# A change to a kernel

A Trainium2 kernel in Tile for eight cores. Each change is traced through the code before it is run; then its result is given, and at the end why.

## The inputs

From the reference program:

~~~python
D_MODEL = 2048
BATCH = 1
SEQ = 256
DEPTH = 1
CHUNK = 64
N_META = 16
EPS = 1e-6
D_SC = D_MODEL
SC_KERNEL = 3
MB_EXPAND = 2
D_INNER = MB_EXPAND * D_MODEL
MB_HEADDIM = 64
MB_HEADS = D_INNER // MB_HEADDIM
MB_GROUPS = 8
MB_STATE = 128
MB_CONV = 4
D_BC = MB_GROUPS * MB_STATE
D_XBC = D_INNER + 2 * D_BC
N_BRANCH = 2
D_FF = 5504
FFN_KERNEL = 3
IN_SIZES = (D_SC, D_SC, D_SC, D_INNER, D_XBC, MB_HEADS, N_BRANCH * D_MODEL)
D_IN_PROJ = 3 * D_SC + D_INNER + D_XBC + MB_HEADS + N_BRANCH * D_MODEL
kernel_name = "hybrid_shortconv_ssd_gated_block"
_drawn_inputs = setup_float32
def setup_float32(seed: int = 0) -> dict:
    key = jax.random.key(0)
    ks = jax.random.split(key, 24)
    f32 = jnp.float32
    nrm = lambda k, shape, s: jax.random.normal(k, shape, f32) * s
    x = nrm(ks[0], (BATCH, SEQ, D_MODEL), 1.0)
    meta_tokens = nrm(ks[1], (N_META, D_MODEL), 1.0)
    norm1_g = 1.0 + nrm(ks[2], (DEPTH, D_MODEL), 0.05)
    w_in = nrm(ks[3], (DEPTH, D_MODEL, D_IN_PROJ), D_MODEL ** -0.5)
    b_gate = nrm(ks[4], (DEPTH, N_BRANCH * D_MODEL), 0.1)
    sc_conv_w = nrm(ks[5], (DEPTH, SC_KERNEL, D_SC), SC_KERNEL ** -0.5)
    mb_conv_w = nrm(ks[6], (DEPTH, MB_CONV, D_XBC), MB_CONV ** -0.5)
    mb_conv_b = nrm(ks[7], (DEPTH, D_XBC), 0.01)
    dt0 = jnp.exp(jax.random.uniform(ks[8], (DEPTH, MB_HEADS), f32)
                  * (math.log(0.1) - math.log(0.001)) + math.log(0.001))
    dt_bias = dt0 + jnp.log(-jnp.expm1(-dt0))
    a_log = jnp.log(jax.random.uniform(ks[9], (DEPTH, MB_HEADS), f32, 1.0, 16.0))
    d_skip = 1.0 + nrm(ks[10], (DEPTH, MB_HEADS), 0.1)
    mb_norm_g = 1.0 + nrm(ks[11], (DEPTH, D_INNER), 0.05)
    w_a = nrm(ks[12], (DEPTH, D_SC, D_MODEL), D_SC ** -0.5)
    w_m = nrm(ks[13], (DEPTH, D_INNER, D_MODEL), D_INNER ** -0.5)
    w_o = nrm(ks[14], (DEPTH, D_MODEL, D_MODEL), D_MODEL ** -0.5)
    norm2_g = 1.0 + nrm(ks[15], (DEPTH, D_MODEL), 0.05)
    w_up = nrm(ks[16], (DEPTH, D_MODEL, 2 * D_FF), D_MODEL ** -0.5)
    ffn_conv_w = nrm(ks[17], (DEPTH, FFN_KERNEL, D_FF), FFN_KERNEL ** -0.5)
    ffn_conv_b = nrm(ks[18], (DEPTH, D_FF), 0.01)
    w_down = nrm(ks[19], (DEPTH, D_FF, D_MODEL), D_FF ** -0.5)
    normf_g = 1.0 + nrm(ks[20], (D_MODEL,), 0.05)
    return {"x": x, "meta_tokens": meta_tokens, "norm1_g": norm1_g, "w_in": w_in,
            "b_gate": b_gate, "sc_conv_w": sc_conv_w, "mb_conv_w": mb_conv_w,
            "mb_conv_b": mb_conv_b, "dt_bias": dt_bias, "a_log": a_log, "d_skip": d_skip,
            "mb_norm_g": mb_norm_g, "w_a": w_a, "w_m": w_m, "w_o": w_o, "norm2_g": norm2_g,
            "w_up": w_up, "ffn_conv_w": ffn_conv_w, "ffn_conv_b": ffn_conv_b,
            "w_down": w_down, "normf_g": normf_g}
def setup_float32(seed=0):
    import zlib
    import numpy as np
    out = dict(_drawn_inputs(seed))
    spreads = {}
    factors = {'mb_conv_b': 8.0, 'ffn_conv_b': 8.0}
    for name, (base, spread) in spreads.items():
        noise = np.random.default_rng([zlib.crc32(name.encode()), seed]).standard_normal(out[name].shape)
        drawn = base * np.exp(spread * noise) if base else spread * noise
        out[name] = __import__('jax').numpy.asarray(drawn.astype(out[name].dtype))
    for name, factor in factors.items():
        out[name] = (out[name] * factor).astype(out[name].dtype)
    return out
def setup_inputs():
    return {k: jnp.asarray(v).astype(jnp.bfloat16) for k, v in setup_float32(0).items()}
~~~

## The kernel

This version passes the check below.

~~~python
from contextlib import ExitStack
import concourse.bass as bass
from concourse import mybir
from concourse.masks import make_identity
C8 = ("core_a", "core_b", "hbm")
BF = mybir.dt.bfloat16
F32 = mybir.dt.float32
I32 = mybir.dt.int32
AL = mybir.AluOpType
AF = mybir.ActivationFunctionType
GROUPS = [list(range(8))]
EPS = 1e-6
D = 2048
KT = 16
def input_shard_spec():
    return {
        "w_a": (None, None, C8),
        "w_m": (None, None, C8),
        "w_o": (None, C8, None),
        "w_down": (None, C8, None),
        "sc_conv_w": (None, None, C8),
        "ffn_conv_w": (None, None, C8),
        "ffn_conv_b": (None, C8),
        "dt_bias": (None, C8),
        "a_log": (None, C8),
        "d_skip": (None, C8),
        "mb_norm_g": (None, C8),
    }
def kernel(tc, ins, outs):
    nc = tc.nc
    out = outs[0]
    V, S, P, T = nc.vector, nc.scalar, nc.gpsimd, nc.tensor
    es = ExitStack()
    with es:
        wp = es.enter_context(tc.sbuf_pool(name="wp", bufs=1))
        cp = es.enter_context(tc.sbuf_pool(name="cp", bufs=1))
        tp = es.enter_context(tc.sbuf_pool(name="tp", bufs=2))
        dp = es.enter_context(tc.tile_pool(name="dp", bufs=1, space=bass.MemoryType.DRAM))
        pp = es.enter_context(tc.psum_pool(name="pp", bufs=4))
        def acc():
            return pp.tile([128, 512], F32, name="acc", tag="acc", bufs=4)
        def tps(shape, dtype):
            return pp.tile(shape, dtype, name="tps", tag="tps", bufs=2)
        def tf(shape=(128, 288)):
            return tp.tile(list(shape), F32, name="tf", tag="tf", bufs=4)
        def tb(shape=(128, 288)):
            return tp.tile(list(shape), BF, name="tb", tag="tb", bufs=6)
        def yacc():
            return pp.tile([128, 512], F32, name="yps", tag="yps", bufs=2)
        def rsqrt(dst, x, t):
            V.tensor_scalar(dst.bitcast(I32), x.bitcast(I32), -0.5, 1597463007.0, AL.mult, AL.add)
            for _ in range(2):
                V.tensor_tensor(t, dst, dst, AL.mult)
                V.scalar_tensor_tensor(t, x, -0.5, t, AL.mult, AL.mult)
                V.scalar_tensor_tensor(dst, t, 1.5, dst, AL.add, AL.mult)
        def xchg(dst, src, stream, **kw):
            with tc.collective(replica_groups=GROUPS, shared_outs=[dst], sems=1, stream=stream) as cc:
                (recv,) = cc.sems
                inc = cc.remote_dma_broadcast_einops(dst, src, remote_sem=recv, **kw)
                cc.wait_inc(recv, inc, acquire=[dst])
        def bcast(dst, src, pat, stream):
            xchg(dst, src, stream, repeat=pat)
        def a2a(dst, src, pat, stream):
            xchg(dst, src, stream, rearrange=pat)
        def rsc(dst, src, stream, pat, **kw):
            with tc.collective(replica_groups=GROUPS, shared_outs=[dst], shared_ins=[src], sems=1, stream=stream) as cc:
                (recv,) = cc.sems
                inc = cc.remote_dma_broadcast_einops(dst, src, remote_sem=recv, reduce=pat, op=AL.add, **kw)
                cc.wait_inc(recv, inc, acquire=[dst], acquire_for_writing=[src])
        def kload(t, src, k0, k1, step):
            for q in range(k0, k1, step):
                nc.sync.dma_start(out=t[:, q:q + step, :], in_=src[:, q:q + step, :])
        def wtile(shape, name, off):
            return wp.tile(shape, BF, name=name, offset=off)
        EO = 93184
        xt = wtile([128, 2, D], "xt", EO)
        mt = wtile([16, D], "mt", EO + 8192)
        mq = wtile([16, D], "mq", 84992)
        sqa = wtile([128, D], "sqa", EO + 12288)
        nc.sync.dma_start(out=mt[:], in_=ins["meta_tokens"][:, :])
        def xload(b):
            for h in range(2):
                nc.sync.dma_start(out=xt[:, b, h * 1024:(h + 1) * 1024],
                                  in_=ins["x"][0, b * 128:(b + 1) * 128, h * 1024:(h + 1) * 1024])
        xload(0)
        r1 = cp.tile([128, 128], BF, name="r1")
        r2 = cp.tile([128, 128], BF, name="r2")
        V.memset(r1[:], 0.0)
        g1r = cp.tile([16, 128], BF, name="g1r")
        S.dma_start(out=g1r[:], in_=ins["norm1_g"][0].rearrange("(k p) -> k p", p=128))
        ident = cp.tile([128, 128], BF, name="ident")
        make_identity(nc, ident[:])
        epst = cp.tile([128, 1], F32, name="epst")
        V.memset(epst[:], EPS)
        dum = cp.tile([128, 1], F32, name="dum")
        S.activation(dum[:], epst[:], AF.Sqrt)
        ones = cp.tile([128, 128], BF, name="ones")
        V.memset(ones[:], 1.0)
        wdum = acc()
        for i in range(20):
            T.matmul(wdum[:, 0:128], ones[:], ones[:], start=True, stop=True)
        pid_s = nc.sync.partition_id()
        pid_g = nc.gpsimd.partition_id()
        mw, mb = ins["mb_conv_w"], ins["mb_conv_b"]
        P.dma_start(out=r1[24:28, :], in_=mb[0, bass.ds(pid_g * 512, 512)].rearrange("(j p) -> j p", p=128))
        for i in range(2):
            P.dma_start(out=r1[16 + 4 * i:20 + 4 * i, :], in_=mw[0, :, bass.ds(pid_g * 128 + 4096 + 1024 * i, 128)])
            P.dma_start(out=r1[28 + i:29 + i, :], in_=mb[0:1, bass.ds(pid_g * 128 + 4096 + 1024 * i, 128)])
        P.dma_start(out=r1[32:38, :], in_=ins["sc_conv_w"][0].rearrange("k (j p) -> (k j) p", p=128))
        P.dma_start(out=r1[38:42, :], in_=ins["mb_norm_g"][0].rearrange("(j p) -> j p", p=128))
        d8 = cp.tile([8, 3], BF, name="d8")
        for i, n in enumerate(("dt_bias", "a_log", "d_skip")):
            P.dma_start(out=d8[:, i:i + 1], in_=ins[n][0].rearrange("(h o) -> h o", o=1))
        wv = ins["w_in"][0].rearrange("(k p) c -> p k c", p=128)
        wxs = wtile([128, 16, 512], "wxs", 0)
        kload(wxs, wv[:, :, bass.ds(pid_s * 512 + 10240, 512)], 0, 8, 2)
        xload(1)
        kload(wxs, wv[:, :, bass.ds(pid_s * 512 + 10240, 512)], 8, 16, 2)
        def wload(name, off, n, col):
            t = wtile([128, 16, n], name, off)
            kload(t, wv[:, :, bass.ds(pid_s * n + col, n)], 0, 16, 4 if n == 256 else 8)
            return t
        for k in range(4):
            nc.sync.dma_start(out=r1[4 * k:4 * k + 4, :], in_=mw[0, k, bass.ds(pid_s * 512, 512)].rearrange("(j p) -> j p", p=128))
        wdt = wload("wdt", 40960, 8, 16384)
        wB = wload("wB", 44032, 128, 14336)
        wz = [wtile([128, 16, 256], "wz%d" % i, 52224 + 8192 * i) for i in range(2)]
        wvz = wv[:, :, bass.ds(pid_s * 512 + 6144, 512)]
        kload(wz[0], wvz[:, :, 0:256], 0, 16, 4)
        wC = wload("wC", 48128, 128, 15360)
        kload(wz[1], wvz[:, :, 256:512], 0, 16, 4)
        wc = wload("wc", 16384, 256, 2048)
        wh = wload("wh", 24576, 256, 4096)
        wb = wload("wb", 32768, 256, 0)
        wga = wload("wga", 68608, 256, 16448)
        wgm = wload("wgm", 76800, 256, 18496)
        ss = cp.tile([128, 24], F32, name="ss")
        rs = cp.tile([128, 4], F32, name="rs")
        xnT = wtile([128, 16, 272], "xnT", 136512)
        p1 = cp.tile([128, 58], F32, name="p1")
        V.memset(ss[:], 1.0)
        def sq_a(src, n, c, lo, hi):
            S.activation(sqa[0:n, lo:hi], src[:, lo:hi], AF.Square, accum_out=ss[0:n, c:c + 1])
        def sq_v(src, n, c, lo, hi):
            V.scalar_tensor_tensor(sqa[0:n, lo:hi], src[:, lo:hi], 1.0, src[:, lo:hi], AL.mult, AL.mult,
                                   accum_out=ss[0:n, c:c + 1])
        dgx = cp.tile([128, 2, 128], BF, name="dgx")
        def xtrans(b):
            for i, (k0, k1) in enumerate(((0, 4), (4, 7), (7, 11), (11, 14), (14, 16))):
                n = k1 - k0
                px = tps([128, 512], F32) if i in (2, 3) else yacc()
                px = px[:, 0:128 * n].rearrange("p (k t) -> p k t", t=128)
                for k in range(k0, k1):
                    T.matmul(px[:, k - k0, :], xt[:, b, k * 128:(k + 1) * 128], dgx[:, b, :], start=True, stop=True)
                dst = xnT[:, :, 16 + 128 * b:144 + 128 * b]
                if i % 2 == 1:
                    for k in range(k0, k1):
                        S.activation(dst[:, k], px[:, k - k0, :], AF.Copy, scale=p1[:, k:k + 1])
                else:
                    V.tensor_tensor(dst[:, k0:k1], px, p1[:, k0:k1].unsqueeze(2).to_broadcast([128, n, 128]), AL.mult)
        x0, x1 = xt[:, 0, :], xt[:, 1, :]
        ET = mybir.EngineType
        d8f = cp.tile([8, 4], F32, name="d8f")
        def root_s(i, c):
            S.activation(rs[:, i:i + 1], ss[:, c + 4:c + 5], AF.Sqrt, bias=epst[:], scale=1.0 / D)
        def root_v(i):
            V.reciprocal(rs[:, i:i + 1], rs[:, i:i + 1])
        def xdiag(b):
            V.tensor_scalar(dgx[:, b, :], ident[:], rs[:, 2 * b:2 * b + 1], None, AL.mult)
        def dummies(n):
            for i in range(n):
                T.matmul(wdum[:, 0:128], ones[:], ones[:], start=True, stop=True)
        with tc.manual_schedule(engines={ET.PE, ET.Activation, ET.DVE}):
            sq_a(mt[:], 16, 8, 0, 1024)
            V.scalar_tensor_tensor(mq[:, 0:1024], mt[:, 1024:2048], 1.0, mt[:, 1024:2048], AL.mult, AL.mult,
                                   accum_out=ss[0:16, 9:10])
            pg1 = tps([128, 16], BF)
            T.transpose(pg1[:], g1r[:], ident[0:16, 0:16])
            V.tensor_copy(p1[:, 0:16], pg1[:])
            V.tensor_reduce(ss[:, 12:13], ss[:, 8:10], mybir.AxisListType.X, AL.add)
            sq_a(x0, 128, 0, 0, 576)
            sq_v(x0, 128, 1, 576, 1024)
            root_s(1, 8)
            sq_a(x0, 128, 2, 1600, 2048)
            sq_v(x0, 128, 3, 1024, 1600)
            root_v(1)
            dg = cp.tile([16, 16], BF, name="dg")
            V.tensor_scalar(dg[:], ident[0:16, 0:16], rs[0:16, 1:2], None, AL.mult)
            V.tensor_reduce(ss[:, 4:5], ss[:, 0:4], mybir.AxisListType.X, AL.add)
            dummies(22)
            pm = tps([128, 16, 16], F32)
            for k in range(16):
                T.matmul(pm[:, k, :], mt[:, k * 128:(k + 1) * 128], dg[:], start=True, stop=True)
            root_s(0, 0)
            root_v(0)
            dummies(4)
            xdiag(0)
            V.tensor_tensor(xnT[:, :, 0:16], pm[:], p1[:, 0:16].unsqueeze(2).to_broadcast([128, 16, 16]), AL.mult)
            xtrans(0)
            sq_a(x1, 128, 16, 0, 512)
            sq_v(x1, 128, 17, 512, 1024)
            sq_a(x1, 128, 18, 1024, 1536)
            sq_v(x1, 128, 19, 1536, 2048)
            V.tensor_reduce(ss[:, 20:21], ss[:, 16:20], mybir.AxisListType.X, AL.add)
            root_s(2, 16)
            root_v(2)
            xdiag(1)
            pxs = [acc() for _ in range(4)]
            def xs_part(lo, hi, k0, k1):
                for k in range(k0, k1):
                    for j in range(4):
                        T.matmul(pxs[j][:, lo:hi], wxs[:, k, j * 128:(j + 1) * 128], xnT[:, k, lo:hi],
                                 start=k == 0, stop=k == 15)
            xs_part(0, 144, 0, 11)
            xtrans(1)
            xs_part(0, 144, 11, 16)
            pdt = tps([128, 512], F32)
            for k in range(16):
                g = 32 * (k % 4)
                T.matmul(pdt[g:g + 8, 0:272], wdt[:, k, :], xnT[:, k, :], start=k < 4, stop=k >= 12,
                         tile_position=(0, g))
            pt = tps([128, 128], BF)
            T.transpose(pt[:], r1[:], ident[:])
            V.tensor_copy(p1[:, 16:46], pt[:, 0:30])
            V.tensor_copy(p1[:, 48:58], pt[:, 32:42])
            xs_part(144, 272, 0, 4)
            for j in range(4):
                for k in range(4, 16):
                    T.matmul(pxs[j][:, 144:272], wxs[:, k, j * 128:(j + 1) * 128], xnT[:, k, 144:272],
                             start=False, stop=k == 15)
            V.memset(d8f[:], 0.0)
            identf = cp.tile([8, 8], F32, name="identf")
            V.tensor_copy(identf[:], ident[0:8, 0:8])
            blk = cp.tile([128, 8, 16], F32, name="blk")
            sel8 = cp.tile([128, 8], BF, name="sel8")
            V.tensor_tensor(sel8[:], ident[:, 0:8], ident[:, 32:40], AL.add)
            V.tensor_tensor(sel8[:], sel8[:], ident[:, 64:72], AL.add)
            t16 = cp.tile([128, 16], F32, name="t16")
            V.tensor_reduce(t16[:], ident[:].rearrange("p (c i) -> p i c", i=16), mybir.AxisListType.X, AL.add)
            selc = cp.tile([128, 8, 128], BF, name="selc")
            P.memset(selc[:], 0.0)
            sd = selc[:, 0, 0:16]
            sd = bass.AP(sd.tensor, sd.offset, [sd.ap[0], (144, 8), (1, 16)])
            V.tensor_copy(sd, t16[:].unsqueeze(1).to_broadcast([128, 8, 16]))
            V.tensor_copy(blk[:], t16[:].unsqueeze(1).to_broadcast([128, 8, 16]))
        spl = cp.tile([128, 272], BF, name="spl")
        P.memset(spl[:], 0.0)
        cmask = cp.tile([128, 272], BF, name="cmask")
        P.memset(cmask[:], 1.0)
        for o2, n in ((0, 128), (128, 128), (256, 16)):
            P.affine_select(out=cmask[:, o2:o2 + n], in_=cmask[:, o2:o2 + n], pattern=[[1, n]], compare_op=AL.is_ge, fill=0.0,
                            base=0, channel_multiplier=-1)
        sel = cp.tile([128, 8, 128], BF, name="sel")
        P.tensor_copy(sel[:], sel8[:].unsqueeze(2).to_broadcast([128, 8, 128]))
        xsT = cp.tile([128, 4, 272], BF, name="xsT")
        bct = cp.tile([128, 2, 272], BF, name="bct")
        def conv_silu(ps, dst, wi, wstep, bi):
            a = tf()
            S.activation(a[:, 0:272], ps, AF.Copy, scale=p1[:, wi + 3 * wstep:wi + 3 * wstep + 1])
            for k in (2, 1, 0):
                d = 3 - k
                V.scalar_tensor_tensor(a[:, d:272], ps[:, 0:272 - d], p1[:, wi + k * wstep:wi + k * wstep + 1], a[:, d:272],
                                       AL.mult, AL.add)
            S.activation(dst, a[:, 0:272], AF.Silu, bias=cbias[:, bi - 40:bi - 39])
        V.tensor_copy(d8f[:, 0:3], d8[:])
        S.activation(d8f[:, 3:4], d8f[:, 1:2], AF.Exp)
        dv = cp.tile([8, 272], F32, name="dv")
        du = cp.tile([8, 272], F32, name="du")
        dtT = cp.tile([8, 272], F32, name="dtT")
        acT = cp.tile([8, 272], F32, name="acT")
        one8 = cp.tile([8, 272], F32, name="one8")
        V.memset(one8[:], 1.0)
        V.tensor_scalar(dv[:], pdt[0:8, 0:272], d8f[:, 0:1], None, AL.add)
        for g in (32, 64, 96):
            V.tensor_tensor(dv[:], pdt[g:g + 8, 0:272], dv[:], AL.add)
        V.scalar_tensor_tensor(du[:], dv[:], -1.0, dv[:], AL.mult, AL.min)
        S.activation(du[:], du[:], AF.Exp)
        S.activation(du[:], du[:], AF.Ln, bias=1.0)
        cbias = cp.tile([128, 6], F32, name="cbias")
        S.activation(cbias[0:8, 0:6], du[:, 0:6], AF.Copy)
        S.activation(cbias[:], p1[:, 40:46], AF.Copy)
        V.scalar_tensor_tensor(dtT[:], dv[:], 0.0, du[:], AL.max, AL.add)
        V.tensor_scalar(dv[:], dtT[:], d8f[:, 3:4], -1.0, AL.mult, AL.mult)
        V.tensor_tensor_scan(acT[:], one8[:], dv[:], 0.0, AL.mult, AL.add)
        P.tensor_copy(spl[0:8, :], acT[:])
        P.tensor_tensor(du[:], acT[:], spl[0:8, :], AL.subtract)
        P.tensor_copy(spl[32:40, :], du[:])
        spm = cp.tile([8, 272], BF, name="spm")
        P.tensor_copy(spm[:], du[:])
        P.tensor_tensor(du[:], du[:], spm[:], AL.subtract)
        P.tensor_copy(spl[64:72, :], du[:])
        P.tensor_copy(r2[0:1, 0:1], spl[64:65, 0:1])
        P.memset(r2[:], 0.0)
        P.dma_start(out=r2[0:16, :], in_=ins["norm2_g"][0].rearrange("(k p) -> k p", p=128))
        for i in range(2):
            P.dma_start(out=r2[16 + 2 * i:18 + 2 * i, :],
                        in_=ins["b_gate"][0, bass.ds(pid_g * 256 + 2048 * i, 256)].rearrange("(j p) -> j p", p=128))
        fw, fb = ins["ffn_conv_w"], ins["ffn_conv_b"]
        for k in range(3):
            P.dma_start(out=r2[24 + 6 * k:29 + 6 * k, :], in_=fw[0, k, 0:640].rearrange("(j p) -> j p", p=128))
            P.dma_start(out=r2[29 + 6 * k:30 + 6 * k, 0:48], in_=fw[0, k:k + 1, 640:688])
        P.dma_start(out=r2[42:47, :], in_=fb[0, 0:640].rearrange("(j p) -> j p", p=128))
        P.dma_start(out=r2[47:48, 0:48], in_=fb[0:1, 640:688])
        halo = dp.tile([8, 2, D], BF, name="halo")
        P.dma_start(out=halo[0], in_=ins["meta_tokens"][14:16, :])
        P.dma_start(out=halo[1:8], in_=ins["x"][0, 0:112, :].rearrange("(s i) d -> s i d", i=16)[:, 14:16, :])
        gfr = cp.tile([8, 256], BF, name="gfr")
        P.dma_start(out=gfr[:], in_=ins["normf_g"].rearrange("(c f) -> c f", c=8))
        gsel = cp.tile([8, 8, 16], BF, name="gsel")
        P.tensor_copy(gsel[:], ident[0:8, 0:8].unsqueeze(2).to_broadcast([8, 8, 16]))
        xrT = cp.tile([128, 2, 16, 18], BF, name="xrT")
        xrs = []
        for b in range(2):
            xr = wp.tile([18, D], BF, name="xr%d" % b, offset=119040 + 4608 * b)
            P.tensor_copy(xr[0:1, 0:1], spl[64:65, 0:1])
            if b == 0:
                P.dma_start(out=xr[0:2, :], in_=halo[bass.ds(pid_g, 1)].rearrange("o i d -> (o i) d"))
                P.dma_start(out=xr[2:18, :], in_=ins["x"][0, bass.ds(pid_g * 16, 16), :])
            else:
                P.dma_start(out=xr[:], in_=ins["x"][0, bass.ds(pid_g * 16 + 126, 18), :])
            xrs.append(xr)
        for j in range(4):
            conv_silu(pxs[j][:, 0:272], xsT[:, j, :], 16 + j, 4, 40 + j)
        def proj(w, c0, lo, hi=272, ps=None):
            ps = ps or acc()
            for k in range(16):
                T.matmul(ps[:, 0:hi - lo], w[:, k, c0:c0 + 128], xnT[:, k, lo:hi], start=k == 0, stop=k == 15)
            return ps
        def xdt_prep():
            xdt = cp.tile([128, 3, 512], BF, name="xdt")
            pn01, pn2 = tps([128, 2, 512], BF), tps([128, 512], BF)
            for c in range(3):
                n = 128 if c < 2 else 16
                pn = pn01[:, c, :] if c < 2 else pn2[0:16]
                for j in range(4):
                    T.transpose(pn[:, j * 128:(j + 1) * 128], xsT[:, j, c * 128:c * 128 + n], ident[:])
                V.tensor_tensor(xdt[0:n, c, :].rearrange("p (h q) -> p h q", q=64), pn.rearrange("p (h q) -> p h q", q=64),
                                dts[c][0:n].unsqueeze(2).to_broadcast([n, 8, 64]), AL.mult)
            return xdt
        def prep():
            r8 = cp.tile([8, 64], F32, name="r8")
            V.memset(r8[:], 1.0)
            V.tensor_scalar(r8[:], r8[:], d8f[:, 2:3], None, AL.mult)
            pst = tps([128, 64], F32)
            pd8 = pst[0:64, 48:56]
            T.transpose(pd8, r8[:], identf[:])
            dsk = cp.tile([128, 4], F32, name="dsk")
            for i in range(2):
                V.tensor_copy(dsk[64 * i:64 * i + 64, :], pd8.rearrange("p (j t) -> p t j", t=2)[:, i, :])
            sc = cp.tile([128, 6, 8], F32, name="sc")
            V.memset(sc[:], 0.0)
            for i, src in enumerate((dtT, acT)):
                for c in range(2):
                    T.transpose(pst[:, 8 * (2 * i + c):8 * (2 * i + c) + 8], src[:, c * 128:(c + 1) * 128], identf[:])
                T.transpose(pst[0:16, 32 + 8 * i:40 + 8 * i], src[:, 256:272], identf[:])
            V.tensor_copy(sc[:, 0:4, :], pst[:, 0:32].rearrange("p (c h) -> p c h", h=8))
            V.tensor_copy(sc[0:16, 4:6, :], pst[0:16, 32:48].rearrange("p (c h) -> p c h", h=8))
            dts = [sc[:, 0, :], sc[:, 1, :], sc[:, 4, :]]
            nac = cp.tile([128, 6, 8], F32, name="nac")
            V.tensor_scalar(nac[:], sc[:], -1.0, None, AL.mult)
            nacs = [nac[:, 2, :], nac[:, 3, :], nac[:, 5, :]]
            return dts, nacs, dsk
        zz = cp.tile([128, 4, 258], BF, name="zz")
        with tc.manual_schedule(engines={ET.PE}):
            for i, w in enumerate((wB, wC)):
                ps = proj(w, 0, 0, ps=yacc())
                conv_silu(ps[:, 0:272], bct[:, i, :], 32 + 4 * i, 1, 44 + i)
                for j in range(2):
                    pz = proj(wz[i], j * 128, 14)
                    S.activation(zz[:, 2 * i + j, :], pz[:, 0:258], AF.Silu)
                    if (i, j) == (1, 0):
                        xdt = xdt_prep()
                if i == 0:
                    dts, nacs, dsk = prep()
        ya = cp.tile([128, 2, 258], BF, name="ya")
        def projg(w, c0, lo):
            ps = acc()
            for k in range(16):
                T.matmul(ps[:, 0:272 - lo], w[:, k, c0:c0 + 128], xnT[:, k, lo:272], start=k == 0, stop=k == 15)
                yield
            return ps
        def sconv():
            for j in range(2):
                pc = yield from projg(wc, j * 128, 12)
                csb = tb()
                S.activation(csb[:, 0:260], pc[:, 0:260], AF.Copy)
                ph = yield from projg(wh, j * 128, 12)
                u = tb()
                V.tensor_tensor(u[:, 0:260], ph[:, 0:260], csb[:, 0:260], AL.mult)
                cv = tf()
                S.activation(cv[:, 0:258], u[:, 2:260], AF.Copy, scale=p1[:, 52 + j:53 + j])
                V.scalar_tensor_tensor(cv[:, 0:258], u[:, 1:259], p1[:, 50 + j:51 + j], cv[:, 0:258], AL.mult, AL.add)
                V.scalar_tensor_tensor(cv[:, 0:258], u[:, 0:258], p1[:, 48 + j:49 + j], cv[:, 0:258], AL.mult, AL.add)
                pb = yield from projg(wb, j * 128, 14)
                V.tensor_tensor(ya[:, j, :], pb[:, 0:258], cv[:, 0:258], AL.mult)
        scg = sconv()
        def fill(n):
            for _ in range(n):
                next(scg, None)
        cbm = cp.tile([128, 432], BF, name="cbm")
        V.memset(cbm[:, 256:272], 0.0)
        y2 = cp.tile([128, 4, 258], BF, name="y2")
        mms = {}
        CH = ((0, 0, 128), (128, 128, 128), (256, 256, 16))
        YM = ((0, 0, 0, 128), (0, 272, 128, 144), (1, 128, 128, 128), (1, 416, 256, 16), (2, 256, 256, 16))
        def head(h):
            pa = tps([128, 512], F32)
            ee = tp.tile([128, 432], BF, name="ee", bufs=3)
            sg = tp.tile([128, 272], F32, name="sg", bufs=3)
            T.matmul(pa[:, 0:272], sel[0:96, h, :], spl[0:96, :], start=True, stop=True)
            for c, (o2, t0, n) in enumerate(CH):
                V.tensor_scalar(sg[:, o2:o2 + n], pa[:, t0:t0 + n], nacs[c][:, h:h + 1], 0.0, AL.add, AL.min)
            S.activation(ee[:, 272:416], pa[:, 128:272], AF.Exp, bias=nacs[0][:, h:h + 1])
            S.activation(ee[:, 416:432], pa[:, 256:272], AF.Exp, bias=nacs[1][:, h:h + 1])
            S.activation(ee[:, 0:272], sg[:], AF.Exp)
            mm = tp.tile([128, 432], BF, name="mm", bufs=4)
            V.tensor_tensor(mm[:], ee[:], cbm[:], AL.mult)
            mms[h] = mm
        sqs = {}
        def pair(j):
            yp = yacc()
            for i, (c, o2, t0, n) in enumerate(YM):
                ns = 128 if c < 2 else 16
                for g in (2 * j, 2 * j + 1):
                    q = 64 * (g % 2)
                    T.matmul(yp[q:q + 64, t0:t0 + n], xdt[0:ns, c, 64 * g:64 * g + 64], mms[g][0:ns, o2:o2 + n],
                             start=i < 2, stop=i in (0, 4))
            V.scalar_tensor_tensor(y2[:, j, :], xsT[:, j, 14:272], dsk[:, j:j + 1], yp[:, 14:272], AL.mult, AL.add)
            V.tensor_tensor(y2[:, j, :], y2[:, j, :], zz[:, j, :], AL.mult)
            sqs[j] = tb()
            S.activation(sqs[j][:, 0:258], y2[:, j, :], AF.Square)
        HV = ((0, 130), (130, 128))
        ym = [cp.tile([128, 4, HV[b][1]], BF, name="ym%d" % b) for b in range(2)]
        ymR = [wtile([128, 8, 4, HV[b][1]], "ymR%d" % b, EO + 8320 * b) for b in range(2)]
        def gnorm():
            pss = yacc()
            for j in range(4):
                T.matmul(pss[:, 0:258], ones[:], sqs[j][:, 0:258], start=j == 0, stop=j == 3)
            ry = tf()
            S.activation(ry[:, 0:258], pss[:, 0:258], AF.Sqrt, bias=epst[:], scale=1.0 / 512.0)
            V.reciprocal(ry[:, 0:258], ry[:, 0:258])
            for b, (lo, n) in enumerate(HV):
                s = slice(lo, lo + n)
                for j in range(4):
                    V.scalar_tensor_tensor(ym[b][:, j, :], y2[:, j, s], p1[:, 54 + j:55 + j], ry[:, s], AL.mult, AL.mult)
                bcast(ymR[b][:], ym[b][:], "R p a f -> S p R a f", "m%d" % b)
        with tc.manual_schedule(engines={ET.PE}):
            fill(8)
            pcb = tps([128, 512], F32)
            BT, CT = bct[:, 0, :], bct[:, 1, :]
            for c, (o2, n) in enumerate(((0, 128), (128, 128), (256, 16))):
                T.matmul(pcb[0:n, o2:o2 + n], BT[:, o2:o2 + n], CT[:, o2:o2 + n], start=True, stop=True)
            T.matmul(pcb[:, 272:416], BT[:, 0:128], CT[:, 128:272], start=True, stop=True)
            T.matmul(pcb[:, 416:432], BT[:, 128:256], CT[:, 256:272], start=True, stop=True)
            V.tensor_tensor(cbm[:, 0:256], pcb[:, 0:256], cmask[:, 0:256], AL.mult)
            V.tensor_tensor(cbm[0:16, 256:272], pcb[0:16, 256:272], cmask[0:16, 256:272], AL.mult)
            V.tensor_copy(cbm[:, 272:432], pcb[:, 272:432])
            head(0)
            fill(4)
            head(1)
            for h in range(2, 8):
                fill(9)
                head(h)
                if h % 2 == 1:
                    pair(h // 2 - 1)
            fill(18)
            pair(3)
            fill(10)
            gnorm()
            fill(100)
        yaA = wtile([128, 8, 2, 258], "yaA", 128256)
        bcast(yaA[:], ya[:], "R p a f -> S p R a f", "a")
        wa = wtile([128, 16, 256], "wa", 44032)
        kload(wa, ins["w_a"][0].rearrange("(k p) c -> p k c", p=128), 0, 16, 4)
        wm = wtile([128, 32, 256], "wm", 52224)
        kload(wm, ins["w_m"][0].rearrange("(k p) c -> p k c", p=128), 0, 32, 4)
        wo = wtile([128, 2, D], "wo", 84992)
        for h in range(2):
            kload(wo[:, :, h * 1024:(h + 1) * 1024], ins["w_o"][0].rearrange("(k p) c -> p k c", p=128)[:, :, h * 1024:(h + 1) * 1024], 0, 2, 1)
        p2 = cp.tile([128, 48], F32, name="p2")
        pt2 = tps([128, 128], BF)
        T.transpose(pt2[:], r2[:], ident[:])
        V.tensor_copy(p2[:, 0:16], pt2[:, 0:16])
        V.tensor_copy(p2[:, 20:48], pt2[:, 20:48])
        V.tensor_scalar(p2[:, 16:20], pt2[:, 16:20], 0.5, None, AL.mult)
        wup = []
        wuv = ins["w_up"][0].rearrange("(k p) c -> p k c", p=128)
        def wup_load(q, dep):
            t = wtile([128, 4, 1376], "wup%d" % q, 11008 * q)
            for h in range(2):
                for i in range(2):
                    if dep is not None and (q > 0 or h == 1):
                        V.tensor_copy(t[0:1, 2 * h, 688 * i:688 * i + 1], dep)
                    nc.sync.dma_start(out=t[:, 2 * h:2 * h + 2, 688 * i:688 * i + 688],
                                      in_=wuv[:, 4 * q + 2 * h:4 * q + 2 * h + 2, bass.ds(pid_s * 688 + 5504 * i, 688)])
            wup.append(t)
        wup_load(0, ym[1][0:1, 0, 0:1])
        wup_load(1, ym[1][0:1, 0, 0:1])
        for b in range(2):
            pr = tps([128, 16, 18], BF)
            for k in range(16):
                T.transpose(pr[:, k, :], xrs[b][:, k * 128:(k + 1) * 128], ident[0:18, 0:18])
            S.activation(xrT[:, b], pr[:], AF.Copy)
        tg = cp.tile([128, 4, 258], BF, name="tg")
        t1 = cp.tile([128, 2, 258], F32, name="t1")
        mix = cp.tile([128, 2, 258], BF, name="mix")
        recv1 = [wtile([128, 8, 288] if b == 0 else [128, 288], "recv1%d" % b, 109824 + 4608 * b) for b in range(2)]
        part = [wtile([128, 8, 16, 18], "part%d" % b, 119040 + 4608 * b) for b in range(2)]
        every = [wtile([128, 8, 16, 18], "every%d" % b, (136512, 128256)[b]) for b in range(2)]
        wd = wtile([128, 6, D], "wd", 44032)
        def wd_load(b, dep):
            for m in range(3 * b, 3 * b + 3):
                n = 128 if m < 5 else 48
                V.tensor_copy(wd[0:1, m, 0:1], dep)
                if m < 5:
                    nc.sync.dma_start(out=wd[:, m, :], in_=ins["w_down"][0, 128 * m:128 * m + n, :])
                else:
                    V.tensor_copy(wd[64:65, m, 0:1], dep)
                    for i in range(2):
                        nc.sync.dma_start(
                            out=wd[64 * i:64 * i + n, m, :].rearrange("p (c t f) -> p c t f", t=2, f=512)[:, :, i, :],
                            in_=ins["w_down"][0, 640:688, :].rearrange("p (c t f) -> p c t f", t=2, f=512)[:, :, i, :])
        hres = cp.tile([128, 2, 256], BF, name="hres")
        gf = cp.tile([128, 256], BF, name="gf")
        pgf = tps([128, 256], F32)
        T.matmul(pgf[:], gsel[:].rearrange("p c i -> p (c i)"), gfr[:], start=True, stop=True)
        S.activation(gf[:], pgf[:], AF.Copy)
        def norm2(b):
            hft = tf()
            hf = hft[:].rearrange("p (d t) -> p d t", t=18)
            if b == 0:
                pr = yacc()
                for r in range(8):
                    T.matmul(pr[:, 0:288], ident[:], recv1[b][:, r, :], start=r == 0, stop=r == 7)
                pr = pr[:, 0:288]
            else:
                pr = recv1[b][:]
            V.tensor_tensor(hf, pr.rearrange("p (d t) -> p d t", t=18), xrT[:, b], AL.add)
            sq = tb()
            S.activation(sq[:], hft[:], AF.Square)
            hb = tb()
            V.tensor_copy(hb[:, 0:256].rearrange("p (j c i) -> p c j i", j=2, c=8),
                          hf.rearrange("p (c j) t -> p c j t", j=2)[:, :, :, 2:18])
            yield
            p18 = tps([128, 18], F32)
            for k in range(16):
                T.matmul(p18[:], ones[:], sq[:, 18 * k:18 * k + 18], start=k == 0, stop=k == 15)
            hgt = tf()
            hg = hgt[:].rearrange("p (d t) -> p d t", t=18)
            V.tensor_tensor(hg, hf, p2[:, 0:16].unsqueeze(2).to_broadcast([128, 16, 18]), AL.mult)
            n18 = tp.tile([128, 3, 18], F32, name="n18")
            V.tensor_scalar(n18[:, 0, :], p18[:], 1.0 / D, EPS, AL.mult, AL.add)
            if b == 0:
                S.activation(n18[:, 1, :], n18[:, 0, :], AF.Sqrt)
                V.reciprocal(n18[:, 1, :], n18[:, 1, :])
            else:
                rsqrt(n18[:, 1, :], n18[:, 0, :], n18[:, 2, :])
            xn2 = tb()
            x3 = xn2[:].rearrange("p (d t) -> p d t", t=18)
            V.tensor_tensor(x3, hg, n18[:, 1, :].unsqueeze(1).to_broadcast([128, 16, 18]), AL.mult)
            bcast(every[b][:], x3, "R p d t -> S p R d t", "e%d" % b)
            if b == 0:
                wup_load(3, x3[0:1, 0, 0:1])
            yield
            pz = tps([128, 256], BF)
            for j in range(2):
                T.transpose(pz[:, j * 128:(j + 1) * 128], hb[:, j * 128:(j + 1) * 128], ident[:])
            S.activation(hres[:, b, :], pz[:], AF.Copy)
            yield
        def gate(b, q):
            lo, n = HV[b]
            pg = proj((wga, wgm)[q // 2], (q % 2) * 128, 14 + lo, 14 + lo + n, yacc() if (b, q) == (1, 0) else None)
            S.activation(tg[:, q, lo:lo + n], pg[:, 0:n], AF.Tanh, bias=p2[:, 16 + q:17 + q], scale=0.5)
        n2 = [norm2(0), norm2(1)]
        with tc.manual_schedule(engines={ET.PE}):
            for q in range(4):
                gate(0, q)
            for b, (lo, n) in enumerate(HV):
                s = slice(lo, lo + n)
                if b == 1:
                    for q in range(1, 4):
                        gate(1, q)
                    S.activation(dum[:], tg[:, 3, 257:258], AF.Sqrt, bias=epst[:], scale=0.0)
                    next(n2[0])
                for j in range(2):
                    pa = acc()
                    for k in range(16):
                        T.matmul(pa[:, 0:n], wa[:, k, j * 128:(j + 1) * 128], yaA[:, k // 2, k % 2, s], start=k == 0, stop=k == 15)
                    V.scalar_tensor_tensor(t1[:, j, s], tg[:, j, s], 1.0, pa[:, 0:n], AL.add, AL.mult)
                if b == 1:
                    next(n2[0])
                for j in range(2):
                    pm_ = acc()
                    for k in range(32):
                        T.matmul(pm_[:, 0:n], wm[:, k, j * 128:(j + 1) * 128], ymR[b][:, k // 4, k % 4, :], start=k == 0, stop=k == 31)
                    tm = tf()
                    V.scalar_tensor_tensor(tm[:, 0:n], tg[:, 2 + j, s], 1.0, pm_[:, 0:n], AL.add, AL.mult)
                    V.tensor_tensor(mix[:, j, s], tm[:, 0:n], t1[:, j, s], AL.add)
                if b == 0:
                    gate(1, 0)
                else:
                    next(n2[0])
                GR = [(d0, min(3, 16 - d0)) for d0 in range(0, 16, 3)]
                phs = [acc() if gi < 4 else yacc() for gi in range(6)]
                def wom(gi, d, j):
                    o = 130 * (d - GR[gi][0])
                    T.matmul(phs[gi][:, o:o + 130], wo[:, j, d * 128:(d + 1) * 128], mix[:, j, 128 * b:128 * b + 130],
                             start=j == 0, stop=j == 1)
                for gi, (d0, nd) in enumerate(GR):
                    wom(gi, d0, 0)
                for gi, (d0, nd) in enumerate(GR):
                    wom(gi, d0, 1)
                    for d in range(d0 + 1, d0 + nd):
                        wom(gi, d, 0)
                        wom(gi, d, 1)
                for gi, (d0, nd) in enumerate(GR):
                    ph_ = phs[gi]
                    a0 = ph_[:, 0:130]
                    src = bass.AP(a0.tensor, a0.offset, [a0.ap[0], (16, 8), (130, nd), (1, 18)])
                    if gi % 2 == 0:
                        V.tensor_scalar(part[b][:, :, d0:d0 + nd, :], src, 0.5, None, AL.mult)
                    else:
                        S.activation(part[b][:, :, d0:d0 + nd, :], src, AF.Copy, scale=0.5)
                if b == 0:
                    wup_load(2, part[0][0:1, 0, 15, 0:1])
                if b == 0:
                    a2a(recv1[b][:], part[b][:].rearrange("p s d t -> p s (d t)"), "R p S f -> S p R f", "r%d" % b)
                else:
                    rsc(recv1[b][:], part[b][:].rearrange("p s d t -> p s (d t)"), "r%d" % b, "R p S f -> S p f")
        fin = [wtile([128, D], "fin%d" % b, EO + 4096 * b) for b in range(2)]
        recvF = [wtile([128, 8, 256] if b else [128, 256], "recvF%d" % b, EO + 8192 + 4096 * b) for b in range(2)]
        gath = [wtile([128, D], "gath%d" % b, 119040 + 4096 * b) for b in range(2)]
        act = [tp.tile([128, 6, 128], BF, name="act") for b in range(2)]
        cyc = [0]
        def facc():
            cyc[0] += 1
            return yacc() if cyc[0] % 3 == 0 else acc()
        def up(b, ms):
            for m in ms:
                n = 128 if m < 5 else 48
                o = 0 if m < 5 else 64
                pu = facc()
                puv = pu[0:n, 0:144].rearrange("p (r t) -> p r t", t=18)
                pv = facc()
                pvv = pv[o:o + n, 0:128].rearrange("p (r t) -> p r t", t=16)
                def mu(k):
                    T.matmul(puv, wup[k // 4][:, k % 4, m * 128:m * 128 + n], every[b][:, :, k, :], start=k == 0, stop=k == 15)
                def mv(k):
                    T.matmul(pvv, wup[k // 4][:, k % 4, 688 + m * 128:688 + m * 128 + n],
                             every[b][:, :, k, 2:18], start=k == 0, stop=k == 15)
                if m < 5:
                    for k in range(16):
                        mu(k)
                    for k in range(16):
                        mv(k)
                else:
                    for k in range(16):
                        mu(k)
                        mv(k)
                uc = tf()[:, 0:128].rearrange("p (r t) -> p r t", t=16)
                V.tensor_scalar(uc[0:n], puv[:, :, 2:18], p2[0:n, 36 + m:37 + m], p2[0:n, 42 + m:43 + m], AL.mult, AL.add)
                V.scalar_tensor_tensor(uc[0:n], puv[:, :, 1:17], p2[0:n, 30 + m:31 + m], uc[0:n], AL.mult, AL.add)
                V.scalar_tensor_tensor(uc[0:n], puv[:, :, 0:16], p2[0:n, 24 + m:25 + m], uc[0:n], AL.mult, AL.add)
                th = tb()[:, 0:128].rearrange("p (r t) -> p r t", t=16)
                S.activation(th[0:n], uc[0:n], AF.Silu)
                if b == 1 and m == 5:
                    S.activation(dum[0:48], th[0:48, 7, 15:16], AF.Sqrt, bias=epst[0:48], scale=0.0)
                vs = pv[0:n, 0:128]
                if m == 5:
                    vt = tf()
                    S.activation(vt[0:n, 0:128], pv[o:o + n, 0:128], AF.Copy)
                    vs = vt[0:n, 0:128]
                V.tensor_tensor(act[b][0:n, m, :], vs, th[0:n].rearrange("p r t -> p (r t)"), AL.mult)
                if m == 5:
                    V.tensor_copy(act[b][64:64 + n, m, :], act[b][0:n, m, :])
        def dm(pf, b, c, m, start, stop, lo=0, hi=512):
            o, n = (64 * (c % 2), 48) if m == 5 else (0, 128)
            T.matmul(pf[:, 0:hi - lo], act[b][o:o + n, m, :], wd[o:o + n, m, c * 512 + lo:c * 512 + hi], start=start, stop=stop)
        def fx(b, c0, c1):
            lo, hi = 512 * c0, 512 * c1
            if b == 0:
                q = c0 // 2
                rsc(recvF[0][64 * q:64 * q + 64], fin[0][:, lo:hi], "f%d%d" % (b, c0),
                    "R (S i) (c f) -> S (c i) f", sizes={"i": 16, "f": 256})
            else:
                xchg(recvF[1][:, 2 * c0:2 * c1, :], fin[1][:, lo:hi], "f%d%d" % (b, c0),
                     rearrange="R (S i) (c f) -> S (R i) c f", sizes={"i": 16, "f": 256})
        def down(b):
            for q in range(2 - b):
                pf = [facc(), facc()]
                for i in range(2):
                    for m in range(5):
                        dm(pf[i], b, 2 * q + i, m, m == 0, False)
                for i in range(2):
                    dm(pf[i], b, 2 * q + i, 5, False, True)
                V.tensor_copy(fin[b][:, q * 1024:q * 1024 + 512], pf[0][:])
                S.activation(fin[b][:, q * 1024 + 512:q * 1024 + 1024], pf[1][:], AF.Copy)
                fx(b, 2 * q, 2 * q + 2)
            if b == 1:
                pf = [facc(), facc(), facc()]
                dm(pf[0], b, 2, 5, True, False)
                dm(pf[1], b, 3, 5, True, False, 0, 256)
                dm(pf[2], b, 3, 5, True, False, 256, 512)
                for m in range(5):
                    dm(pf[0], b, 2, m, False, m == 4)
                V.tensor_copy(fin[b][:, 1024:1536], pf[0][:])
                fx(b, 2, 3)
                for m in range(5):
                    dm(pf[1], b, 3, m, False, m == 4, 0, 256)
                    dm(pf[2], b, 3, m, False, m == 4, 256, 512)
                V.tensor_copy(fin[b][:, 1536:1792], pf[1][:, 0:256])
                S.activation(fin[b][:, 1792:2048], pf[2][:, 0:256], AF.Copy)
                fx(b, 3, 4)
        def final(b):
            ps = facc()
            T.matmul(ps[:, 0:256], ident[:], hres[:, b, :], start=True, stop=False)
            if b == 0:
                T.matmul(ps[:, 0:256], ident[:], recvF[0][:], start=False, stop=True)
            else:
                for c in range(6):
                    T.matmul(ps[:, 0:256], selc[:, c, :], recvF[1][:, c, :], start=False, stop=False)
                wps = tps([128, 512], F32)
                for _ in range(12):
                    T.matmul(wps[:, 0:128], ones[:], act[1][:, 0, :], start=True, stop=True)
                for c in range(6, 8):
                    T.matmul(ps[:, 0:256], selc[:, c, :], recvF[1][:, c, :], start=False, stop=c == 7)
            fsq = tf()[:, 0:256]
            fss = tp.tile([128, 4], F32, name="fss")
            S.activation(fsq, ps[:, 0:256], AF.Square, accum_out=fss[:, 0:1])
            yield
            pg = tf()[:, 0:256]
            V.tensor_tensor(pg, ps[:, 0:256], gf[:], AL.mult)
            p1_ = tps([128, 2], F32)
            T.matmul(p1_[:, 0:1], blk[:].rearrange("p c i -> p (c i)"), fss[:, 0:1], start=True, stop=True)
            if b == 1:
                S.activation(fss[:, 2:3], p1_[:, 0:1], AF.Sqrt, bias=epst[:], scale=1.0 / D)
                V.reciprocal(fss[:, 2:3], fss[:, 2:3])
            else:
                V.tensor_scalar(fss[:, 1:2], p1_[:, 0:1], 1.0 / D, EPS, AL.mult, AL.add)
                rsqrt(fss[:, 2:3], fss[:, 1:2], fss[:, 3:4])
            ob = tb()[:, 0:256]
            V.tensor_scalar(ob, pg, fss[:, 2:3], None, AL.mult)
            for q in range(2):
                xchg(gath[b][:, 1024 * q:1024 * q + 1024], ob[64 * q:64 * q + 64], "g%d%d" % (b, q),
                     repeat="R (c i) f -> S (R i) (c f)", sizes={"i": 16, "c": 4})
                nc.sync.dma_start(out=out[0, b * 128:(b + 1) * 128, 1024 * q:1024 * q + 1024],
                                  in_=gath[b][:, 1024 * q:1024 * q + 1024])
        f = [final(0), final(1)]
        with tc.manual_schedule(engines={ET.PE}):
            up(0, range(1))
            wd_load(0, act[0][0:1, 0, 0:1])
            up(0, range(1, 2))
            wd_load(1, act[0][0:1, 1, 0:1])
            next(n2[1])
            up(0, range(2, 3))
            next(n2[1])
            up(0, range(3, 6))
            next(n2[1])
            down(0)
            up(1, range(3))
            next(f[0])
            up(1, range(3, 4))
            next(f[0], None)
            up(1, range(4, 6))
            down(1)
            next(f[1])
            next(f[1], None)
~~~

## The check

Each version is built for the chip and then run in the instruction-level simulator with its race detector on. The run must end, and the outputs must be finite and agree with the reference within bounds. A version can fail by a data race, a semaphore race, a deadlock, NaN or inf, wrong values, a read of memory that it has not written, or a refusal by the build. The simulator fills memory that was never written with NaN and refuses most reads of bytes that still belong to an earlier tile. Tile gives a tile its slot at its first write; tiles of one tag take their slots in the order in which the code first writes them, while other ready work may be reordered; a deadlock over slots is found when the kernel is built.

## Change 1, to the kernel above

~~~diff
--- before.py
+++ after.py
@@ -264,6 +264,7 @@
             S.activation(dst, a[:, 0:272], AF.Silu, bias=cbias[:, bi - 40:bi - 39])
         V.tensor_copy(d8f[:, 0:3], d8[:])
         S.activation(d8f[:, 3:4], d8f[:, 1:2], AF.Exp)
+        S.activation(dum[0:8], d8f[:, 3:4], AF.Softplus)
         dv = cp.tile([8, 272], F32, name="dv")
         du = cp.tile([8, 272], F32, name="du")
         dtT = cp.tile([8, 272], F32, name="dtT")
@@ -273,13 +274,10 @@
         V.tensor_scalar(dv[:], pdt[0:8, 0:272], d8f[:, 0:1], None, AL.add)
         for g in (32, 64, 96):
             V.tensor_tensor(dv[:], pdt[g:g + 8, 0:272], dv[:], AL.add)
-        V.scalar_tensor_tensor(du[:], dv[:], -1.0, dv[:], AL.mult, AL.min)
-        S.activation(du[:], du[:], AF.Exp)
-        S.activation(du[:], du[:], AF.Ln, bias=1.0)
+        S.activation(dtT[:], dv[:], AF.Softplus)
         cbias = cp.tile([128, 6], F32, name="cbias")
-        S.activation(cbias[0:8, 0:6], du[:, 0:6], AF.Copy)
+        S.activation(cbias[0:8, 0:6], dtT[:, 0:6], AF.Copy)
         S.activation(cbias[:], p1[:, 40:46], AF.Copy)
-        V.scalar_tensor_tensor(dtT[:], dv[:], 0.0, du[:], AL.max, AL.add)
         V.tensor_scalar(dv[:], dtT[:], d8f[:, 3:4], -1.0, AL.mult, AL.mult)
         V.tensor_tensor_scan(acT[:], one8[:], dv[:], 0.0, AL.mult, AL.add)
         P.tensor_copy(spl[0:8, :], acT[:])
@@ -329,12 +327,15 @@
         def xdt_prep():
             xdt = cp.tile([128, 3, 512], BF, name="xdt")
             pn01, pn2 = tps([128, 2, 512], BF), tps([128, 512], BF)
+            pns = [pn01[:, 0, :], pn01[:, 1, :], pn2[0:16]]
             for c in range(3):
                 n = 128 if c < 2 else 16
-                pn = pn01[:, c, :] if c < 2 else pn2[0:16]
                 for j in range(4):
-                    T.transpose(pn[:, j * 128:(j + 1) * 128], xsT[:, j, c * 128:c * 128 + n], ident[:])
-                V.tensor_tensor(xdt[0:n, c, :].rearrange("p (h q) -> p h q", q=64), pn.rearrange("p (h q) -> p h q", q=64),
+                    T.transpose(pns[c][:, j * 128:(j + 1) * 128], xsT[:, j, c * 128:c * 128 + n], ident[:])
+            for c in range(3):
+                n = 128 if c < 2 else 16
+                V.tensor_tensor(xdt[0:n, c, :].rearrange("p (h q) -> p h q", q=64),
+                                pns[c].rearrange("p (h q) -> p h q", q=64),
                                 dts[c][0:n].unsqueeze(2).to_broadcast([n, 8, 64]), AL.mult)
             return xdt
         def prep():
@@ -344,15 +345,15 @@
             pst = tps([128, 64], F32)
             pd8 = pst[0:64, 48:56]
             T.transpose(pd8, r8[:], identf[:])
-            dsk = cp.tile([128, 4], F32, name="dsk")
-            for i in range(2):
-                V.tensor_copy(dsk[64 * i:64 * i + 64, :], pd8.rearrange("p (j t) -> p t j", t=2)[:, i, :])
             sc = cp.tile([128, 6, 8], F32, name="sc")
             V.memset(sc[:], 0.0)
             for i, src in enumerate((dtT, acT)):
                 for c in range(2):
                     T.transpose(pst[:, 8 * (2 * i + c):8 * (2 * i + c) + 8], src[:, c * 128:(c + 1) * 128], identf[:])
                 T.transpose(pst[0:16, 32 + 8 * i:40 + 8 * i], src[:, 256:272], identf[:])
+            dsk = cp.tile([128, 4], F32, name="dsk")
+            for i in range(2):
+                V.tensor_copy(dsk[64 * i:64 * i + 64, :], pd8.rearrange("p (j t) -> p t j", t=2)[:, i, :])
             V.tensor_copy(sc[:, 0:4, :], pst[:, 0:32].rearrange("p (c h) -> p c h", h=8))
             V.tensor_copy(sc[0:16, 4:6, :], pst[0:16, 32:48].rearrange("p (c h) -> p c h", h=8))
             dts = [sc[:, 0, :], sc[:, 1, :], sc[:, 4, :]]
@@ -370,8 +371,20 @@
                     S.activation(zz[:, 2 * i + j, :], pz[:, 0:258], AF.Silu)
                     if (i, j) == (1, 0):
                         xdt = xdt_prep()
+                    cbm = cp.tile([128, 432], BF, name="cbm")
+                    V.memset(cbm[:, 256:272], 0.0)
+                    pcb = yacc()
+                    BT, CT = bct[:, 0, :], bct[:, 1, :]
+                    for c, (o2, n) in enumerate(((0, 128), (128, 128), (256, 16))):
+                        T.matmul(pcb[0:n, o2:o2 + n], BT[:, o2:o2 + n], CT[:, o2:o2 + n], start=True, stop=True)
+                    T.matmul(pcb[:, 272:416], BT[:, 0:128], CT[:, 128:272], start=True, stop=True)
+                    T.matmul(pcb[:, 416:432], BT[:, 128:256], CT[:, 256:272], start=True, stop=True)
+                    V.tensor_tensor(cbm[:, 0:256], pcb[:, 0:256], cmask[:, 0:256], AL.mult)
+                    V.tensor_tensor(cbm[0:16, 256:272], pcb[0:16, 256:272], cmask[0:16, 256:272], AL.mult)
+                    V.tensor_copy(cbm[:, 272:432], pcb[:, 272:432])
                 if i == 0:
                     dts, nacs, dsk = prep()
+        S.activation(dum[:], zz[:, 3, 257:258], AF.Exp)
         ya = cp.tile([128, 2, 258], BF, name="ya")
         def projg(w, c0, lo):
             ps = acc()
@@ -397,8 +410,6 @@
         def fill(n):
             for _ in range(n):
                 next(scg, None)
-        cbm = cp.tile([128, 432], BF, name="cbm")
-        V.memset(cbm[:, 256:272], 0.0)
         y2 = cp.tile([128, 4, 258], BF, name="y2")
         mms = {}
         CH = ((0, 0, 128), (128, 128, 128), (256, 256, 16))
@@ -445,18 +456,7 @@
                     V.scalar_tensor_tensor(ym[b][:, j, :], y2[:, j, s], p1[:, 54 + j:55 + j], ry[:, s], AL.mult, AL.mult)
                 bcast(ymR[b][:], ym[b][:], "R p a f -> S p R a f", "m%d" % b)
         with tc.manual_schedule(engines={ET.PE}):
-            fill(8)
-            pcb = tps([128, 512], F32)
-            BT, CT = bct[:, 0, :], bct[:, 1, :]
-            for c, (o2, n) in enumerate(((0, 128), (128, 128), (256, 16))):
-                T.matmul(pcb[0:n, o2:o2 + n], BT[:, o2:o2 + n], CT[:, o2:o2 + n], start=True, stop=True)
-            T.matmul(pcb[:, 272:416], BT[:, 0:128], CT[:, 128:272], start=True, stop=True)
-            T.matmul(pcb[:, 416:432], BT[:, 128:256], CT[:, 256:272], start=True, stop=True)
-            V.tensor_tensor(cbm[:, 0:256], pcb[:, 0:256], cmask[:, 0:256], AL.mult)
-            V.tensor_tensor(cbm[0:16, 256:272], pcb[0:16, 256:272], cmask[0:16, 256:272], AL.mult)
-            V.tensor_copy(cbm[:, 272:432], pcb[:, 272:432])
             head(0)
-            fill(4)
             head(1)
             for h in range(2, 8):
                 fill(9)
~~~

### Trace

1. The hunks, in order:
   - Hunk 1 adds `S.activation(dum[0:8], d8f[:, 3:4], AF.Softplus)` (reads `d8f`, writes `dum`).
   - Hunk 2 replaces the min/Exp/Ln/max chain by `S.activation(dtT[:], dv[:], AF.Softplus)`; the first `cbias` write now reads `dtT`.
   - Hunk 3, in `xdt_prep`, issues all twelve transposes before the three multiplies, through views `pns` (tag `tps`, 2 slots).
   - Hunk 4, in `prep`, moves the `dsk` copies after the transposes into `pst`.
   - Hunk 5 puts the `cbm`/`pcb` block into the projection loops, with `pcb = yacc()` (tag `yps`, 2 slots), and adds a dummy Exp into `dum`.
   - Hunk 6 removes the old `cbm` tile and memset.
   - Hunk 7 removes the old `pcb` block, `fill(8)` and `fill(4)`.

2. Softplus value. The old chain gave max(dv,0) + ln(1 + exp(min(-dv,dv))), since -dv min dv is -|dv|. That is softplus(dv), so `AF.Softplus` computes the same function. `dtT` is F32 [8,272] and so is `dv`; `d8f[:, 3:4]` is written by the Exp one line earlier. Is `Softplus` a member of the enum with a table? The Trainium skill (ScalarE: Activation LUTs) gives a list that ends in an ellipsis and does not name it. This point stays unknown; the verdict cannot rest on it.

3. `du` after the change. Its remaining first write is `P.tensor_tensor(du[:], acT[:], spl[0:8, :], AL.subtract)`, which writes all [8,272]. Then `spl[32:40]`, `spm` and the second subtract read it. No reader is left without a writer. The `cbias[0:8, 0:6]` write reads `dtT[:, 0:6]`, written just above, and `cbias[:]` is overwritten afterwards from `p1[:, 40:46]`. That closes hunks 1 and 2 as to memory.

4. Hunk 3. `pn01` is [128,2,512] BF, 2048 bytes, one bank; `pn2` is another. Both were held together before, so two slots suffice. `pns[2] = pn2[0:16]` has 16 rows, and the c = 2 transposes take `xsT[:, j, 256:272]`, 16 columns, giving 16 output rows. The multiplies use `n` = 128, 128, 16 and `dts[c][0:n]`. Can PE stall on a slot? The last `tps` users before them are `pdt`, `pt` and `pst`, each ended by reads that need no later PE instruction. Two transposes into different halves of `pn01` accumulate nothing. Clean.

5. Hunk 4. `pd8 = pst[0:64, 48:56]` is transposed first; the later transposes write columns 0 to 47. PE writes with `first_mm` clear bits, not data, as the Trainium skill (PSUM) states, and no accumulation follows. So `pd8` still holds its values when `dsk` is copied. `sc` rows and the reads of rows 0:16 are unchanged. Clean.

6. Hunk 5, indentation. `for j in range(2):` stands at 16 columns, `if (i, j) == (1, 0):` at 20, and `xdt = xdt_prep()` at 24. The added `cbm = cp.tile(...)` stands at 20. So the block is not under the `if`; it is in the body of the j loop and runs at (0,0), (0,1), (1,0) and (1,1). Four trips, four `cbm` tiles, four `pcb` tiles.

7. Slots over four trips. `cbm` is in `cp` with bufs=1, so each new tile waits until the previous one's accesses end. On trips 0 to 2 the only accessors are the memset, two multiplies and one copy of that trip, all on VectorE; nothing later uses an old `cbm`, because the name is rebound. `yps` has two slots: `ps` of wB, `pcb`, `pcb`, `ps` of wC, `pcb`, `pcb`. Each is freed by its own readers on ScalarE or VectorE. `ps` at i = 0 is freed by `conv_silu`, which needs `cbias` and `p1`; those need `pdt` and `pt`, issued on PE earlier. No cycle appears.

8. Operands on trip (0,0). `bct = cp.tile([128, 2, 272], BF, name="bct")` has no memset. Its only writer is `conv_silu(ps[:, 0:272], bct[:, i, :], ...)`. At i = 0 this writes `bct[:, 0, :]` only. The block then takes `BT, CT = bct[:, 0, :], bct[:, 1, :]` and issues `T.matmul(pcb[0:n, o2:o2 + n], BT[:, o2:o2 + n], CT[:, o2:o2 + n], ...)` with o2 = 0, n = 128. Who has written `CT[:, 0:128]`? Nobody: the write of `bct[:, 1, :]` is traced only at i = 1, later in the code.

9. Could scheduling bring the write ahead? PE follows code order under `tc.manual_schedule(engines={ET.PE})`. The i = 1 write depends on `proj(wC, 0, 0, ps=yacc())`, PE work issued after both i = 0 trips. It also becomes a write after a read against these matmuls, so Tile orders it behind them. On every schedule, five matmuls at (0,0) and five at (0,1) read 272 columns of `bct[:, 1, :]` that were never written, across all 128 partitions.

10. Does the bad value reach the output? The simulator has NaN in those bytes; if the read were let through, `pcb` of the i = 0 trips would be NaN, and multiplying by `cmask` would leave NaN. At (1,0) and (1,1) `bct[:, 1, :]` is written, and the last `cbm` is correct: rows 0:128 of columns 0:256, rows 0:16 of 256:272 over the memset, and 272:432. `head` reads that last tile. So the output would be right; the fault is the read itself, and any NaN stays on the way.

11. The rest of hunks 5 to 7. `S.activation(dum[:], zz[:, 3, 257:258], AF.Exp)` reads a column of `zz` written at (1,1), since 258 columns are written. `pcb` at (1,0) reads `BT` and `CT` both written. Removing `fill(8)` and `fill(4)` leaves `fill(100)` at the end; the six `fill(9)`, `fill(18)` and `fill(10)` give 82 steps, and the generator has 2 × 48 = 96 matmul yields, so `fill(100)` exhausts it and `ya` is fully written before `bcast`. `head(0)` and `head(1)` are adjacent, each taking one `tps` slot freed by VectorE and ScalarE; `mm` has 4 slots and `pair(0)` comes after `head(3)`. Clean.

12. Weighing. The certain fault is the matmul at (0,0) reading `bct[:, 1, :]` before any instruction writes it, on every schedule. NaN in `pcb` could only be its consequence and would come second. The one thing that could come earlier is a build refusal of `AF.Softplus`, which the code does not settle. The forecast is a failure by a read of memory that was never written.

Verdict before the run: it reads memory that it has not written, or goes out of bounds (chance of passing: 4 in 100).

### Result

The version read memory that it had not written, or went out of bounds.

~~~text
concourse.bass_interp.WorkerFailure: Worker process crashed during simulation: 1 (exit code 1), 2 (exit code 1), 3 (exit code 1), 4 (exit code 1), 5 (exit code 1), 6 (exit code 1), 7 (exit code 1), 8 (exit code 1)
Worker 1 raised RuntimeError: Attempt to read data for sbuf tensor bct_542 (id: 45) accessed memory that's uninitialized
(The other workers' errors are in this exception's `raised`, and on stderr.)
~~~

## Trying a fix

Step 8 found this fault: `bct_542` is the tile `bct`, whose half `bct[:, 1, :]` the `CT` operand reads at (0,0); all eight workers stop there. The repair has to run the block once, after `conv_silu` of i = 1: under the existing `(1, 0)` branch.

~~~diff
--- before.py
+++ after.py
@@ -372,15 +372,15 @@
                     if (i, j) == (1, 0):
                         xdt = xdt_prep()
-                    cbm = cp.tile([128, 432], BF, name="cbm")
-                    V.memset(cbm[:, 256:272], 0.0)
-                    pcb = yacc()
-                    BT, CT = bct[:, 0, :], bct[:, 1, :]
-                    for c, (o2, n) in enumerate(((0, 128), (128, 128), (256, 16))):
-                        T.matmul(pcb[0:n, o2:o2 + n], BT[:, o2:o2 + n], CT[:, o2:o2 + n], start=True, stop=True)
-                    T.matmul(pcb[:, 272:416], BT[:, 0:128], CT[:, 128:272], start=True, stop=True)
-                    T.matmul(pcb[:, 416:432], BT[:, 128:256], CT[:, 256:272], start=True, stop=True)
-                    V.tensor_tensor(cbm[:, 0:256], pcb[:, 0:256], cmask[:, 0:256], AL.mult)
-                    V.tensor_tensor(cbm[0:16, 256:272], pcb[0:16, 256:272], cmask[0:16, 256:272], AL.mult)
-                    V.tensor_copy(cbm[:, 272:432], pcb[:, 272:432])
+                        cbm = cp.tile([128, 432], BF, name="cbm")
+                        V.memset(cbm[:, 256:272], 0.0)
+                        pcb = yacc()
+                        BT, CT = bct[:, 0, :], bct[:, 1, :]
+                        for c, (o2, n) in enumerate(((0, 128), (128, 128), (256, 16))):
+                            T.matmul(pcb[0:n, o2:o2 + n], BT[:, o2:o2 + n], CT[:, o2:o2 + n], start=True, stop=True)
+                        T.matmul(pcb[:, 272:416], BT[:, 0:128], CT[:, 128:272], start=True, stop=True)
+                        T.matmul(pcb[:, 416:432], BT[:, 128:256], CT[:, 256:272], start=True, stop=True)
+                        V.tensor_tensor(cbm[:, 0:256], pcb[:, 0:256], cmask[:, 0:256], AL.mult)
+                        V.tensor_tensor(cbm[0:16, 256:272], pcb[0:16, 256:272], cmask[0:16, 256:272], AL.mult)
+                        V.tensor_copy(cbm[:, 272:432], pcb[:, 272:432])
                 if i == 0:
                     dts, nacs, dsk = prep()
~~~

At (1,0) both halves of `bct` have a writer earlier in the code, so the five matmuls wait for written bytes. One `cbm` and one `pcb` remain; `pcb` is the third `yps` tile and takes the slot that `conv_silu` of i = 0 frees. `cbias` needs `dtT`, so `Softplus` ran before `BT` could be read. Its values against the reference are the main remaining risk, a small one. Chance of passing: 88 in 100.

The patched version passed the check.

The pass confirms the cure: the block runs once, after both halves are written. The change is kept; the patched version was not run on a chip. The place behind both loops would serve too. "all eight workers stop there": eight crashed, but the printed error is Worker 1's. "`pcb` is the third `yps` tile": third in these loops, ninth in all, after six from `xtrans`. No run tested the other hunks alone.

## Why change 1 failed

The deciding rule, that a matmul may not read bytes before something writes them, comes from the check and the message. A tile filled one index per trip is whole only after the trip that fills its last index. Before the change the block stood in a later `tc.manual_schedule`, behind both loops, so each half of `bct` had its writer earlier in the code.

On a chip the first trips would compute from leftover bytes, but `cbm` and `pcb` are taken anew each trip, and `head` uses only the last `cbm`, built from written halves. By the code the result would survive, with wasted work; this was not run.

The trace in hindsight. The forecast was right, by the real cause. Steps 6 and 8 decided it; step 9 rightly excluded a schedule that helps. The recounts hold: ten matmuls over the two i = 0 trips, 54 + 18 + 10 = 82 fill steps, 2 × 48 = 96 yields.

Step 2 left open whether `AF.Softplus` builds. The first run reached simulation and the patched version passed, so that doubt is settled for the builder and the simulator. Steps 4, 5 and 11 on the reordered `xdt_prep`, `prep` and fills agree with that pass.

To carry over. When a block is moved into a nest of loops, read its indentation against the condition beside it, and check at the first trip that, of a tile filled one index per trip, every slice that the block reads has already been written.
